# A change to a kernel

A Trainium2 kernel in Tile for eight cores. Each change is traced through the code before it is run; then its result is given, and at the end why.

## The inputs

From the reference program:

~~~python
D_MODEL = 1024
BATCH = 1
SEQ = 2048
DEPTH = 1
ATTN_HEADS = 4
ATTN_HEAD_DIM = 64
ATTN_V_DIM = 2 * ATTN_HEAD_DIM
ATTN_WIDTH = ATTN_HEADS * ATTN_V_DIM
QK_COLS = ATTN_HEADS * 2 * ATTN_HEAD_DIM
Q_BLOCK = 128
CONV_CHANNELS = D_MODEL // 2
CONV_WIDTH = 31
N_BRANCHES = 2
IN_COLS = 2 * QK_COLS + ATTN_WIDTH + 2 * CONV_CHANNELS + N_BRANCHES * D_MODEL
N_GROUPS = 4
EXPERTS_PER_GROUP = 8
N_EXPERTS = N_GROUPS * EXPERTS_PER_GROUP
EXPERT_FF = D_MODEL // 2
TOP_K = 2
MOE_BLOCK = 128
PLE_DIM = 256
EPS = 1e-6
kernel_name = "hybrid_diffattn_conformer_hmoe_block"
~~~

The reference program's inputs, by name, type and shape, before any split over the cores:

~~~text
x: bfloat16 [1, 2048, 1024]
p: bfloat16 [1, 1, 2048, 256]
norm_mix: bfloat16 [1, 1024]
w_in: bfloat16 [1, 1024, 4608]
b_conv_in: bfloat16 [1, 1024]
b_gate: bfloat16 [1, 2048]
q_norm: bfloat16 [1, 2, 64]
k_norm: bfloat16 [1, 2, 64]
lambda_q1: bfloat16 [1, 64]
lambda_k1: bfloat16 [1, 64]
lambda_q2: bfloat16 [1, 64]
lambda_k2: bfloat16 [1, 64]
subln: bfloat16 [1, 128]
w_attn_out: bfloat16 [1, 512, 1024]
conv_w: bfloat16 [1, 31, 512]
conv_b: bfloat16 [1, 512]
conv_ln_g: bfloat16 [1, 512]
conv_ln_b: bfloat16 [1, 512]
w_conv_out: bfloat16 [1, 512, 1024]
b_conv_out: bfloat16 [1, 1024]
w_o: bfloat16 [1, 1024, 1024]
norm_ffn: bfloat16 [1, 1024]
w_router_group: bfloat16 [1, 1024, 4]
b_router_group: bfloat16 [1, 4]
w_router_expert: bfloat16 [1, 1024, 32]
b_router_expert: bfloat16 [1, 32]
w1: bfloat16 [1, 32, 1024, 512]
w3: bfloat16 [1, 32, 1024, 512]
w2: bfloat16 [1, 32, 512, 1024]
norm_ple: bfloat16 [1, 1024]
w_ple_gate: bfloat16 [1, 1024, 1024]
b_ple_gate: bfloat16 [1, 1024]
w_ple_proj: bfloat16 [1, 256, 1024]
~~~

## The kernel

This version passes the check below. Parts that the changes do not touch are left out, as marked.

~~~python
import contextlib
import concourse.bass as bass
import concourse.tile as tile
from concourse import mybir
from concourse.libnrt import PhysicalAddress, get_dma_mask_from_physical, logical_to_physical_core_id
BF = mybir.dt.bfloat16
F16 = mybir.dt.float16
F32 = mybir.dt.float32
I32 = mybir.dt.int32
ALU = mybir.AluOpType
AF = mybir.ActivationFunctionType
AX = mybir.AxisListType
RG = [list(range(8))]
EPS = 1e-6
BIG = 1.0e30
NBMAX = 23
NBSTAT = 8
NBFAST = 9
PIECES = ((0, 0, 512), (0, 512, 1024), (1, 0, 256), (1, 256, 512), (1, 512, 768), (1, 768, 1024))
LNS = 8.317766166719343
def input_shard_spec():
    return {}
def kernel(tc, ins, outs):
    nc = tc.nc
    V, S, G, T, SY = nc.vector, nc.scalar, nc.gpsimd, nc.tensor, nc.sync
    st = contextlib.ExitStack()
    def pool(name, bufs=1, side=None):
        return st.enter_context(tc.sbuf_pool(name=name, bufs=bufs, side=side))
    P = pool("persist", side="left")
    small = pool("small", bufs=2, side="left")
    mm_pool = st.enter_context(tc.psum_pool(name="mm", bufs=2))
    def mm(shape, dt=F32, tag="mm"):
        return mm_pool.tile(shape, dt, name=tag, tag=tag)
# ... lines 34 to 40 left out
    ident_h = P.tile([128, 128], F16, name="ident_h")
    ident_b = P.tile([128, 128], BF, name="ident_b")
# ... lines 43 to 45 left out
    mask_q = P.tile([128, 128], BF, name="mask_q")
    G.memset(mask_q[:], 0.0)
    G.affine_select(out=mask_q[:], in_=mask_q[:], pattern=[[-1, 128]], compare_op=ALU.is_ge, fill=-BIG, base=0, channel_multiplier=1)
    mask_k = P.tile([128, 128], BF, name="mask_k")
    G.memset(mask_k[:], 0.0)
    G.affine_select(out=mask_k[:], in_=mask_k[:], pattern=[[1, 128]], compare_op=ALU.is_ge, fill=-BIG, base=0, channel_multiplier=-1)
    ones_ln = P.tile([128, 128], F16, name="ones_ln")
    G.memset(ones_ln[:], 1.0 / 512)
    ones_f = P.tile([128, 128], F16, name="ones_f")
    G.memset(ones_f[:], 1.0)
    tri = P.tile([128, 128], F16, name="tri")
    G.memset(tri[:], 0.0)
    G.affine_select(out=tri[:], in_=tri[:], pattern=[[-1, 128]], compare_op=ALU.is_ge, fill=1.0, base=0, channel_multiplier=1)
    onesrow = P.tile([1, 128], BF, name="onesrow")
    G.memset(onesrow[:], 1.0)
    iota8 = P.tile([128, 8], F32, name="iota8")
    G.iota(iota8[:], pattern=[[1, 8]], base=0, channel_multiplier=0, allow_small_or_imprecise_dtypes=True)
    iota128 = P.tile([128, 128], F16, name="iota128")
    G.iota(iota128[:], pattern=[[1, 128]], base=0, channel_multiplier=0, allow_small_or_imprecise_dtypes=True)
    tokid = P.tile([128, 16], F32, name="tokid")
    G.iota(tokid[:], pattern=[[128, 16]], base=0, channel_multiplier=1, allow_small_or_imprecise_dtypes=True)
    partb = P.tile([128, 2], F32, name="partb")
    G.iota(partb[:], pattern=[[0, 2]], base=0, channel_multiplier=1, allow_small_or_imprecise_dtypes=True)
    iota_nb = P.tile([128, NBMAX], F32, name="iota_nb")
    G.iota(iota_nb[:], pattern=[[1, NBMAX]], base=0, channel_multiplier=0, allow_small_or_imprecise_dtypes=True)
    lns = P.tile([128, 1], F32, name="lns")
    G.memset(lns[:], LNS)
    hmask = P.tile([128, 1], F32, name="hmask")
    V.tensor_scalar(out=hmask[:], in0=iota8[:, bass.ds(pid_v, 1)], scalar1=1.0, scalar2=None, op0=ALU.min)
    def rsqrt(src, n, where=None):
        where = where or small
        y = where.tile([128, n], F32, name="rsq_y", tag=f"rsq_y{n}")
        a = where.tile([128, n], F32, name="rsq_a", tag=f"rsq_a{n}")
        ti = where.tile([128, n], I32, name="rsq_i", tag=f"rsq_i{n}")
        V.tensor_scalar(out=ti[:], in0=src.bitcast(I32), scalar1=1, scalar2=None, op0=ALU.arith_shift_right)
        half = where.tile([128, n], F32, name="rsq_h", tag=f"rsq_h{n}")
        V.tensor_scalar(out=half[:], in0=src, scalar1=-0.5, scalar2=None, op0=ALU.mult)
        V.tensor_scalar(out=y[:].bitcast(I32), in0=ti[:], scalar1=-1.0, scalar2=float(0x5F3759DF), op0=ALU.mult, op1=ALU.add)
        for _ in range(2):
# ... lines 85 to 91 left out
    def mean_rstd(ss, n, inv):
        v = small.tile([128, n], F32, name="mr", tag=f"mr{n}")
        V.tensor_scalar(out=v[:], in0=ss, scalar1=inv, scalar2=EPS, op0=ALU.mult, op1=ALU.add)
        return rsqrt(v[:], n)
    def col_load(name, src, n):
        t_ = P.tile([128, n], BF, name=name + "_b")
        SY.dma_start(out=t_[:], in_=src)
        f = P.tile([128, n], F32, name=name)
        V.tensor_copy(out=f[:], in_=t_[:])
        return f
    def opened(name, bufs=1, side="right"):
        es = contextlib.ExitStack()
        return es, es.enter_context(tc.sbuf_pool(name=name, bufs=bufs, side=side))
# ... lines 105 to 111 left out
    xo = P.tile([128, 2, 1024], BF, name="xo")
    xh = E2.tile([128, 1024], BF, name="xh")
# ... lines 114 to 117 left out
    wqkv = E1.tile([128, 8, 1536], BF, name="wqkv")
# ... lines 119 to 121 left out
    w_c = LW.tile([128, 8, 1024], BF, name="w_c", tag="wbig")
    for q in range(4):
        SY.dma_start(out=w_c[:, 2 * q : 2 * q + 2, :], in_=w_in[:, 2 * q : 2 * q + 2, 1536:2560])
    KA = [K_.tile([128, 8, 128], F16, name=f"KA{b}") for b in range(2)]
    KL = [K_.tile([128, 8, 128], F16, name=f"KL{b}") for b in range(2)]
    QA = [K_.tile([128, 8, 128], F16, name=f"QA{b}") for b in range(2)]
    VV = [K_.tile([128, 8, 132], F16, name=f"VV{b}") for b in range(2)]
# ... lines 129 to 131 left out
    aG = [A.tile([128, 8, 128], F16, name=f"aG{b}") for b in range(2)]
    wAll = [P.tile([128, 8, 32], F16, name=f"wAll{b}") for b in range(2)]
    tAll = nc.dram_tensor("tAll", [2048, 1024], F16)
    recv = [nc.dram_tensor(f"recv{b}", [1024, 1024], BF) for b in range(2)]
    yds = [nc.dram_tensor(f"yd{b}", [1024, 1024], BF) for b in range(2)]
# ... lines 137 to 139 left out
    def exchange(dst, src, acq, **pat):
        sm = sems.pop(0)
        inc = cc.remote_dma_broadcast_einops(dst, src, remote_sem=sm, **pat)
        cc.wait_inc(sm, inc, acquire=[acq])
    gqb = E1.tile([128, 2, 2, 64], BF, name="gqb")
    SY.dma_start(out=gqb[:, 0], in_=ins["q_norm"][0:1].to_broadcast([128, 2, 64]))
    SY.dma_start(out=gqb[:, 1], in_=ins["k_norm"][0:1].to_broadcast([128, 2, 64]))
    gqk = E1.tile([128, 2, 64], F32, name="gqk")
    V.scalar_tensor_tensor(out=gqk[:], in0=gqb[:, 0], scalar=0.125, in1=gqb[:, 1], op0=ALU.mult, op1=ALU.mult)
    uP = E2.tile([128, 2, 8, 128], F16, name="uP")
    uH = E2.tile([128, 8, 64], F16, name="uH")
    xg = E1.tile([128, 2, 2, 8, 128], F16, name="xg")
    rq = P.tile([128, 2], F32, name="rq")
    eq = P.tile([128, 2], F32, name="eq")
    gb8 = g_mix[:].unsqueeze(2)
    for b in (0, 1, 2):
        pp = 64 if b == 2 else 128
        src = xh[0:64, :] if b == 2 else xo[:, b, :]
        ss = small.tile([128, 1], F32, name="ss", tag="ss")
        if b == 2:
            V.memset(ss[:], 1.0)
        junk = small.tile([128, 1024], F16, name="junk", tag="junk", bufs=1)
        S.activation(out=junk[0:pp, :], in_=src, func=AF.Square, accum_out=ss[0:pp, :])
        ms = small.tile([128, 1], F32, name="ms", tag="ms")
        V.tensor_scalar(out=ms[:], in0=ss[:], scalar1=1.0 / 1024, scalar2=EPS, op0=ALU.mult, op1=ALU.add)
        if b < 2:
            u = E1.tile([128, 1024], F16, name="u", tag="u", bufs=2)
            r2 = small.tile([128, 2], F32, name="r2", tag="r2")
# ... lines 168 to 175 left out
            x32 = E1.tile([128, 8, 128], F32, name="x32", tag="x32")
# ... lines 177 to 185 left out
        u = E1.tile([128, 1024], F16, name="u", tag="u", bufs=2)
        V.tensor_scalar(out=u[0:pp, :], in0=src, scalar1=r[0:pp, :], scalar2=None, op0=ALU.mult)
# ... lines 188 to 191 left out
        V.tensor_tensor(out=dst[:], in0=pt[:, :, 0:pp], in1=gb8.to_broadcast([128, 8, pp]), op=ALU.mult)
    for b in range(2):
        raw = E1.tile([128, 2, 8, 64], F32, name="raw", tag="raw")
        for c in (2, 0, 1):
# ... lines 196 to 202 left out
            else:
                vs = E1.tile([128, 4, 2, 128], F16, name="vs", tag="vs")
                for m in range(2):
                    S.activation(out=vs[:, :, m, :], in_=pv[:].rearrange("p (h v) -> p h v", h=4), func=AF.Copy, scale=rq[:, b : b + 1])
        sq = E1.tile([128, 16, 64], F16, name="sq", tag="sq")
        rawf = raw[:].rearrange("p c s d -> p (c s) d")
        S.activation(out=sq[:], in_=rawf, func=AF.Square, scale=0.25)
        ssq = small.tile([128, 16], F32, name="ssq", tag="ssq")
        V.tensor_reduce(out=ssq[:], in_=sq[:], axis=AX.X, op=ALU.add)
        V.tensor_scalar(out=ssq[:], in0=ssq[:], scalar1=0.25, scalar2=eq[:, b : b + 1], op0=ALU.mult, op1=ALU.add)
        rs = rsqrt(ssq[:], 16)
        V.tensor_tensor(out=rawf, in0=rawf, in1=rs[:].unsqueeze(2).to_broadcast([128, 16, 64]), op=ALU.mult)
        t1 = E1.tile([128, 8, 2, 64], F16, name="t1", tag="t1")
        t2 = E1.tile([128, 8, 2, 64], F16, name="t2", tag="t2")
        rq_ = raw[:, 0].rearrange("p (h m) d -> p h (m d)", m=2)
        V.tensor_tensor(out=rq_, in0=rq_, in1=gqk[:].rearrange("p m d -> p (m d)").unsqueeze(1).to_broadcast([128, 4, 128]), op=ALU.mult)
        V.tensor_copy(out=t1[:, :, 0, :], in_=raw[:, 0])
        S.activation(out=t1[:, :, 1, :], in_=raw[:, 1], func=AF.Copy)
        S.activation(out=t2[:, :, 0, :], in_=raw[:, 1], func=AF.Copy)
        V.tensor_tensor(out=t2[:, :, 1, :], in0=raw[:, 0], in1=t1[:, :, 0, :], op=ALU.subtract)
        V.memset(t1[:, :, 1, 0:1], 1.0)
        V.memset(t2[:, :, 1, 0:1], 0.0)
        t3 = E1.tile([128, 8, 64], F16, name="t3", tag="t3")
        V.tensor_tensor(out=t3[:], in0=raw[:, 1], in1=t2[:, :, 0, :], op=ALU.subtract)
        f3 = E1.tile([64, 8, 128], F16, name="f3", tag="f3")
        f1 = E1.tile([128, 8, 128], F16, name="f1", tag="f1")
        f2 = E1.tile([128, 8, 128], F16, name="f2", tag="f2")
# ... lines 230 to 240 left out
        V.tensor_copy(out=f3[:], in_=pt[0:64])
# ... lines 242 to 255 left out
    W1 = MW.tile([128, 32, 512], BF, name="W1")
    subg = col_load("subg", ins["subln"][0].rearrange("(d o) -> d o", o=1), 1)
    V.tensor_scalar(out=subg[:], in0=subg[:], scalar1=0.8, scalar2=None, op0=ALU.mult)
    lamv = E2.tile([128, 4, 64], BF, name="lamv")
    for j, n in enumerate(("lambda_q1", "lambda_k1", "lambda_q2", "lambda_k2")):
        SY.dma_start(out=lamv[:, j, :], in_=ins[n][0:1, :].to_broadcast([128, 64]))
    lprod = E2.tile([128, 2, 64], F32, name="lprod")
    V.tensor_tensor(out=lprod[:], in0=lamv[:, 0::2, :], in1=lamv[:, 1::2, :], op=ALU.mult)
    lsum = P.tile([128, 2], F32, name="lsum")
    V.tensor_reduce(out=lsum[:], in_=lprod[:], axis=AX.X, op=ALU.add)
    S.activation(out=lsum[:], in_=lsum[:], func=AF.Exp)
    nlam = P.tile([128, 1], F32, name="nlam")
    V.tensor_tensor(out=nlam[:], in0=lsum[:, 1:2], in1=lsum[:, 0:1], op=ALU.subtract)
    V.tensor_scalar(out=nlam[:], in0=nlam[:], scalar1=-0.2, scalar2=None, op0=ALU.add)
    m65 = [AW.tile([128, 4, 65], F16, name=f"m65_{j}", bufs=1) for j in range(4)]
    for j in range(4):
        G.memset(m65[j][:], 0.0)
    aS = [(A if b else AW).tile([128, 8, 128], F16, name=f"aS{b}", bufs=1) for b in range(2)]
    def keys(j, n):
        return KA[j // 8][:, j % 8 : j % 8 + n, :]
    mxs = {}
    def attn_max_row(b, i):
        g, e = divmod(i, 4)
        if e == 0:
            mxs[b, g] = AW.tile([128, 4, 4], F32, name="mx", tag="mx")
# ... lines 281 to 291 left out
        V.tensor_reduce(out=mt[:, e, 64:65], in_=mx[:, e, 0 : len(chunks)], axis=AX.X, op=ALU.max, negate=True)
    def attn_max_end(b, g):
        mt = m65[2 * b + g]
        pm = mm([128, 4, 128], F16, tag="s1")
        for e in range(4):
            T.transpose(pm[0:65, e, :], in_=mt[:, e, :], identity=ident_h[:])
        V.tensor_copy(out=QA[b][64:65, 4 * g : 4 * g + 4, :], in_=pm[64:65])
    def attn_out(b, g, visit=None):
        acc = [mm([128, 2, 132], tag="acc") for _ in range(2)]
        behind = {}
        for kb in range(8 * b + 4 * g + 4):
# ... lines 303 to 313 left out
            pT = AW.tile([128, 512], F16, name="pT", tag="pT", bufs=3)
# ... lines 315 to 317 left out
        for a in range(2):
            rl = AW.tile([128, 2, 1], F32, name="rl", tag="rl")
# ... lines 320 to 322 left out
    def attn_send(b):
        exchange(aG[b][:], aS[b][:], aG[b][:], rearrange="R p S f -> S p R f")
    aTs = {}
    def warm(a, b, n):
        if n == 0:
            return
        pw_ = mm([128, 512], tag="s2")
        for _ in range(n):
            T.matmul(pw_[:], lhsT=a, rhs=b, start=True, stop=True)
    def row_pre(b, RP, ta, th, bh):
        aGv = aG[b][:].rearrange("p (h m) v -> p h m v", m=2)
        ad = RP.tile([128, 4, 128], F32, name="ad", tag=ta, bufs=2)
        V.scalar_tensor_tensor(out=ad[:], in0=aGv[:, :, 1, :], scalar=nlam[:], in1=aGv[:, :, 0, :], op0=ALU.mult, op1=ALU.add)
        asq = RP.tile([128, 4, 128], F32, name="asq", tag=ta, bufs=2)
        S.activation(out=asq[:], in_=ad[:], func=AF.Square)
        s4 = small.tile([128, 4], F32, name="s4", tag="s4")
        V.tensor_reduce(out=s4[:], in_=asq[:], axis=AX.X, op=ALU.add)
        r4 = mean_rstd(s4[:], 4, 1.0 / 128)
        ah = RP.tile([128, 4, 128], F16, name="ah", tag=th, bufs=bh)
        scaled = V.tensor_tensor(out=ah[:], in0=ad[:], in1=r4[:].unsqueeze(2).to_broadcast([128, 4, 128]), op=ALU.mult)
        return ah, scaled
    def row_turn(b, ah):
        pt = mm([128, 4, 128], F16, tag="acc")
        for k in range(4):
            turned = T.transpose(pt[:, k, :], in_=ah[:, k, :], identity=ident_h[:])
        aT = A.tile([128, 4, 128], F16, name=f"aT{b}")
        V.tensor_scalar(out=aT[:], in0=pt[:], scalar1=subg[:], scalar2=None, op0=ALU.mult)
        aTs[b] = aT
        return turned
# ... lines 352 to 358 left out
    cw = E2.tile([31, 512], BF, name="cw")
    SY.dma_start(out=cw[:], in_=ins["conv_w"][0])
    cwT = E2.tile([128, 4, 31], F32, name="cwT")
# ... lines 362 to 364 left out
        V.tensor_copy(out=cwT[:, ct, :], in_=pt[:, 0:31])
    bci = col_load("bci", ins["b_conv_in"][0].rearrange("(k p) -> p k", p=128), 8)
    V.tensor_scalar(out=bci[:, 4:8], in0=bci[:, 4:8], scalar1=0.5, scalar2=None, op0=ALU.mult)
# ... lines 368 to 370 left out
    V.tensor_scalar(out=clg[:], in0=clg[:], scalar1=0.5, scalar2=None, op0=ALU.mult)
    V.tensor_scalar(out=clb[:], in0=clb[:], scalar1=0.5, scalar2=None, op0=ALU.mult)
    bco = col_load("bco", ins["b_conv_out"][0].rearrange("(k p) -> p k", p=128), 8)
    bg = col_load("bg", ins["b_gate"][0].rearrange("(k p) -> p k", p=128), 16)
    V.tensor_scalar(out=bg[:], in0=bg[:], scalar1=0.5, scalar2=None, op0=ALU.mult)
    sel = E2.tile([128, 32], F16, name="sel")
    with nc.allow_low_precision("sums of zeros and a one"):
        V.tensor_reduce(out=sel[:], in_=ident_h[:].rearrange("p (c m) -> p m c", m=32), axis=AX.X, op=ALU.add)
    dg = E2.tile([128, 4, 31, 32], BF, name="dg")
# ... lines 380 to 386 left out
    cT = E2.tile([128, 4, 2, 160], F16, name="cT")
    for ct in range(4):
# ... lines 389 to 395 left out
        th = E3.tile([128, 2, 160], F32, name="th", tag="th", bufs=2)
        S.activation(out=th[:], in_=pg[:], func=AF.Tanh, scale=0.5, bias=bci[:, 4 + ct : 5 + ct])
        V.tensor_scalar(out=th[:], in0=th[:], scalar1=0.5, scalar2=0.5, op0=ALU.mult, op1=ALU.add)
        V.scalar_tensor_tensor(out=cT[:, ct], in0=pa[:], scalar=bci[:, ct : ct + 1], in1=th[:], op0=ALU.add, op1=ALU.mult)
    V.tensor_scalar(out=cT[:, :, 0, 0:32], in0=cT[:, :, 0, 0:32], scalar1=hmask[:], scalar2=None, op0=ALU.mult)
    E4s, E4 = opened("e4")
    w_co = E2.tile([128, 4, 1024], BF, name="w_co")
    gta = A.tile([128, 8, 256], F16, name="gta")
    gtb = E2.tile([128, 8, 256], F16, name="gtb")
    wgs = {}
    def gate_load(gc):
        wgs[gc] = E3.tile([128, 8, 256], BF, name="wg", tag="wg", bufs=4)
        SY.dma_start(out=wgs[gc][:], in_=w_in[:, :, 2560 + gc * 256 : 2816 + gc * 256])
    def gate_chunk(gc):
        if gc not in wgs:
            gate_load(gc)
        for j in range(2):
            pg = mm([128, 256], tag="s2")
            for k in range(8):
                T.matmul(pg[:], lhsT=wgs[gc][:, k, j * 128 : (j + 1) * 128], rhs=uP[:, :, k, :], start=(k == 0), stop=(k == 7))
            i = gc * 2 + j
            S.activation(out=(gta if i < 8 else gtb)[:, i % 8, :], in_=pg[:], func=AF.Tanh, scale=0.5, bias=bg[:, i : i + 1])
# ... lines 418 to 420 left out
    w_ao = LW.tile([128, 4, 1024], BF, name="w_ao", tag="wmid")
    w_o = LW.tile([128, 8, 1024], BF, name="w_o", tag="wbig")
    SY.dma_start(out=w_ao[:], in_=ins["w_attn_out"][0].rearrange("(k p) n -> p k n", p=128))
    SY.dma_start(out=w_o[:], in_=ins["w_o"][0].rearrange("(k p) n -> p k n", p=128))
    cv = E4.tile([128, 2, 4, 256], F16, name="cv")
    for ct in range(4):
# ... lines 427 to 439 left out
        part = E4.tile([128, 4, 256], F16, name="part", tag="part", bufs=2)
# ... lines 441 to 462 left out
    mu = E4.tile([128, 2, 256], F32, name="mu")
    V.tensor_copy(out=mu[:], in_=pst[:])
    var = E4.tile([128, 256], F32, name="var")
    V.tensor_tensor(out=var[:], in0=mu[:, 0, :], in1=mu[:, 0, :], op=ALU.mult)
    V.tensor_tensor(out=var[:], in0=mu[:, 1, :], in1=var[:], op=ALU.subtract)
    V.tensor_scalar(out=var[:], in0=var[:], scalar1=0.0, scalar2=EPS, op0=ALU.max, op1=ALU.add)
    rv_ = rsqrt(var[:], 256, E4)
    xn = E4.tile([128, 4, 256], F32, name="xn")
    G.tensor_tensor(out=xn[:], in0=cv[:, 0], in1=mu[:, 0, :].unsqueeze(1).to_broadcast([128, 4, 256]), op=ALU.subtract)
    V.tensor_tensor(out=xn[:], in0=xn[:], in1=rv_[:].unsqueeze(1).to_broadcast([128, 4, 256]), op=ALU.mult)
    c2 = cv[:, 0]
    for ct in range(4):
        th = E4.tile([128, 256], F32, name="th2", tag="th2", bufs=2)
        V.tensor_scalar(out=xn[:, ct, :], in0=xn[:, ct, :], scalar1=clg[:, ct : ct + 1], scalar2=clb[:, ct : ct + 1], op0=ALU.mult, op1=ALU.add)
# ... lines 477 to 480 left out
    V.tensor_scalar(out=gtb[:], in0=gtb[:], scalar1=1.0, scalar2=None, op0=ALU.add)
    def expert_load(dst, name, n, es=range(4)):
        for e in es:
            pid_e = SY.snap(pid_sy + 8 * e)
            SY.dma_start(out=dst[:, e * n : e * n + n, :], in_=ins[name][0].rearrange("e (k p) n -> p e k n", p=128)[:, bass.ds(pid_e, 1)].rearrange("p e k n -> p (e k) n"))
    expert_load(W1, "w1", 8)
    zt = E2.tile([128, 1024], BF, name="zt")
# ... lines 488 to 490 left out
    def row_head(b, RW, tag):
        bs = slice(b * 128, (b + 1) * 128)
        mas = []
        for q in range(2):
            pa = mm([128, 4, 128])
            for d in range(4):
                for k in range(4):
                    headed[b] = T.matmul(pa[:, d, :], lhsT=w_ao[:, k, (4 * q + d) * 128 : (4 * q + d + 1) * 128], rhs=aTs[b][:, k, :], start=(k == 0), stop=(k == 3))
            ma = RW.tile([128, 4, 128], F32, name="ma", tag=tag, bufs=2)
            V.scalar_tensor_tensor(out=ma[:], in0=gta[:, 4 * q : 4 * q + 4, bs], scalar=1.0, in1=pa[:], op0=ALU.add, op1=ALU.mult)
            mas.append(ma)
        return mas
    def merge(b, mT, mas, q):
        bs = slice(b * 128, (b + 1) * 128)
        return V.tensor_tensor(out=mT[:, 4 * q : 4 * q + 4, :], in0=mas[q][:], in1=mb[:, 4 * q : 4 * q + 4, bs], op=ALU.add)
    headed = {}
    mas0 = row_head(0, AW, "ad")
    mT0 = AW.tile([128, 8, 128], F16, name="mT0", bufs=1)
    mb = A.tile([128, 8, 256], F16, name="mb")
# ... lines 510 to 513 left out
        V.scalar_tensor_tensor(out=mb[:, d, :], in0=pb[:], scalar=bco[:, d : d + 1], in1=gtb[:, d, :], op0=ALU.add, op1=ALU.mult)
# ... lines 515 to 520 left out
    W3 = MW2.tile([128, 32, 512], BF, name="W3")
    W2 = MW2.tile([128, 16, 1024], BF, name="W2")
    expert_load(W3, "w3", 8, (0, 1))
    Rs, R_ = opened("route", side="left")
    def bcast_load(name, src):
        t_ = P.tile([128, 1024], BF, name=name)
        SY.dma_start(out=t_[:], in_=src.to_broadcast([128, 1024]))
        return t_
    gffn = bcast_load("gffn", ins["norm_ffn"][0:1, :])
    gple = bcast_load("gple", ins["norm_ple"][0:1, :])
    wr = P.tile([128, 8, 36], BF, name="wr")
    SY.dma_start(out=wr[:, :, 0:4], in_=ins["w_router_group"][0].rearrange("(k p) n -> p k n", p=128))
    SY.dma_start(out=wr[:, :, 4:36], in_=ins["w_router_expert"][0].rearrange("(k p) n -> p k n", p=128))
    br = P.tile([1, 36], BF, name="br")
    SY.dma_start(out=br[:, 0:4], in_=ins["b_router_group"][0:1, :])
    SY.dma_start(out=br[:, 4:36], in_=ins["b_router_expert"][0:1, :])
    def norm_row(src, gain, dst):
        ss = small.tile([128, 2], F32, name="ss2", tag="ss3")
        junk = small.tile([128, 1024], F16, name="junk2", tag="junk", bufs=1)
        for n in range(2):
            ns = slice(n * 512, (n + 1) * 512)
            S.activation(out=junk[:, ns], in_=src[:, ns], func=AF.Square, accum_out=ss[:, n : n + 1])
        V.tensor_tensor(out=ss[:, 0:1], in0=ss[:, 0:1], in1=ss[:, 1:2], op=ALU.add)
        r = mean_rstd(ss[:, 0:1], 1, 1.0 / 1024)
        V.scalar_tensor_tensor(out=dst, in0=src, scalar=r[:], in1=gain[:], op0=ALU.mult, op1=ALU.mult)
    def row_T(src, dst):
        pt = mm([128, 8, 128], F16)
        for k in range(8):
            T.transpose(pt[:, k, :], in_=src[:, k * 128 : (k + 1) * 128], identity=ident_h[:])
        V.tensor_copy(out=dst, in_=pt[:])
    def rt(shape, name, dt=F32):
        return R_.tile(shape, dt, name=name, tag=name)
    weighed = {}
    def exp_of(x, shape):
        S.activation(out=x[:], in_=x[:], func=AF.Tanh, scale=0.5)
        den = rt(shape, "expden")
        V.tensor_scalar(out=den[:], in0=x[:], scalar1=-1.0, scalar2=1.0, op0=ALU.mult, op1=ALU.add)
        V.reciprocal(out=den[:], in_=den[:])
        V.scalar_tensor_tensor(out=x[:], in0=x[:], scalar=1.0, in1=den[:], op0=ALU.add, op1=ALU.mult)
# ... lines 560 to 564 left out
        V.tensor_reduce(out=gmax[:], in_=gl, axis=AX.X, op=ALU.max)
        gmask = rt([128, 1, 4], "gmask")
        V.tensor_tensor(out=gmask[:], in0=gl, in1=gmax[:].to_broadcast([128, 1, 4]), op=ALU.is_equal)
        gs = rt([128, 1, 4], "gs")
        V.tensor_tensor(out=gs[:], in0=gl, in1=gmax[:].to_broadcast([128, 1, 4]), op=ALU.subtract)
# ... lines 570 to 616 left out
    h = P.tile([128, 2, 1024], F32, name="h")
    L = P.tile([128, 2, 36], F32, name="L")
    w32 = P.tile([128, 2, 4, 8], F16, name="w32")
    rid = P.tile([128, 2, 2], I32, name="rid")
    routed = {}
    merges = {}
    def row_stage(b, RW, mT):
# ... lines 624 to 628 left out
        tt = RW.tile([128, 1024], F16, name="tt", tag="tt")
        norm_row(h[:, b, :], gffn, tt[:])
        exchange(tAll[b * 1024 : b * 1024 + 1024, :].rearrange("(r p) d -> p r d", r=8), tt[:], tAll[b * 1024 : b * 1024 + 1024, :], repeat="R p d -> S p R d")
        tT = RW.tile([128, 8, 128], F16, name="tT", tag="mT")
# ... lines 633 to 640 left out
    def ix(shape, name, dt=F32, b=0):
        return R_.tile(shape, dt, name=f"{name}{b}", tag=f"{name}{b}")
    oh = R_.tile([128, 16, 128], F16, name="oh")
    wv = R_.tile([128, 16], F32, name="wv")
    hitA = R_.tile([128, 2, 4, 8], F16, name="hitA")
    pos = R_.tile([128, 2, 4, 8], F32, name="pos")
    cumA = R_.tile([128, 2, 4, 8], F32, name="cumA")
    left = R_.tile([128, 4], F32, name="left")
    zer = R_.tile([128, 8], F32, name="zer")
    V.memset(zer[:], 1.0)
    def rank(b):
# ... lines 652 to 665 left out
        V.tensor_tensor(out=pos[:, b], in0=pos[:, b], in1=pw[:, 0], op=ALU.add)
        pz = ix([128, 4, 8], "pz", b=b)
        V.scalar_tensor_tensor(out=pz[:], in0=pos[:, b], scalar=1.0, in1=hit, op0=ALU.add, op1=ALU.mult)
        p8 = ix([128, 8], "p8", b=b)
        V.tensor_reduce(out=p8[:], in_=pz[:].rearrange("p g t -> p t g"), axis=AX.X, op=ALU.add)
        li = ix([128, 8], "li", I32, b=b)
        V.tensor_scalar(out=li[:], in0=p8[:], scalar1=-1.0, scalar2=None, op0=ALU.add)
        V.tensor_scalar(out=li[:], in0=li[:], scalar1=127, scalar2=None, op0=ALU.bitwise_and)
        lo = ix([128, 8], "lo", F16, b=b)
        V.tensor_copy(out=lo[:], in_=li[:])
        return lo, at_pe
    def one_hot(b, lo):
        V.tensor_tensor(out=oh[:, 8 * b : 8 * b + 8, :], in0=iota128[:].unsqueeze(1).to_broadcast([128, 8, 128]), in1=lo[:].unsqueeze(2).to_broadcast([128, 8, 128]), op=ALU.is_equal)
    gidx = P.tile([128, NBMAX], I32, name="gidx")
    wsl = P.tile([128, NBMAX], F32, name="wsl")
    sidx = P.tile([128, NBMAX], I32, name="sidx")
    sidx1 = P.tile([128, NBMAX], I32, name="sidx1")
    ctl = P.tile([128, NBMAX - NBSTAT + 2], I32, name="ctl")
    def place(blk, bs, j0, nb, tag):
        nt = 8 * len(bs)
        ts = slice(8 * bs[0], 8 * bs[0] + nt)
        hi = ix([128, len(bs), 8], "hi" + tag)
        for b in range(len(bs)):
            V.tensor_reduce(out=hi[:, b], in_=blk[:, b].rearrange("p g t -> p t g"), axis=AX.X, op=ALU.add)
        hif = hi[:].rearrange("p b t -> p (b t)")
        ohh = ix([128, nt, nb], "ohh" + tag)
        V.tensor_tensor(out=ohh[:], in0=iota_nb[:, 1 : 1 + nb].unsqueeze(1).to_broadcast([128, nt, nb]), in1=hif.unsqueeze(2).to_broadcast([128, nt, nb]), op=ALU.is_equal)
        vals = ix([128, nt, 2, nb], "vals" + tag, F16)
        V.tensor_tensor(out=vals[:, :, 0, :], in0=ohh[:], in1=tokid[:, ts].unsqueeze(2).to_broadcast([128, nt, nb]), op=ALU.mult)
        V.tensor_tensor(out=vals[:, :, 1, :], in0=ohh[:], in1=wv[:, ts].unsqueeze(2).to_broadcast([128, nt, nb]), op=ALU.mult)
        pidx = mm([128, 2, nb])
        for t_ in range(nt):
            at_pe = T.matmul(pidx[:], lhsT=oh[:, ts.start + t_, :], rhs=vals[:, t_, :, :], start=(t_ == 0), stop=(t_ == nt - 1))
        js = slice(j0, j0 + nb)
        V.tensor_copy(out=gidx[:, js], in_=pidx[:, 0, :])
        V.tensor_copy(out=wsl[:, js], in_=pidx[:, 1, :])
        sidf = ix([128, nb], "sidf" + tag)
        V.tensor_scalar(out=sidf[:], in0=wsl[:, js], scalar1=0.0, scalar2=8192.0, op0=ALU.is_equal, op1=ALU.mult)
        V.tensor_tensor(out=sidf[:], in0=sidf[:], in1=pidx[:, 0, :], op=ALU.add)
        placed = V.tensor_copy(out=sidx[:, js], in_=sidf[:])
        if len(bs) > 1:
            low = ix([128, nb], "low" + tag)
            V.tensor_scalar(out=low[:], in0=sidf[:], scalar1=1024.0, scalar2=16384.0, op0=ALU.is_lt, op1=ALU.mult)
            V.scalar_tensor_tensor(out=low[:], in0=sidf[:], scalar=-1024.0, in1=low[:], op0=ALU.add, op1=ALU.add)
            V.tensor_copy(out=sidx1[:, js], in_=low[:])
        return at_pe, placed
    def index_early():
        inb = ix([128, 4, 8], "inb", F16)
        V.scalar_tensor_tensor(out=inb[:], in0=pos[:, 0], scalar=127.5, in1=hitA[:, 0], op0=ALU.is_lt, op1=ALU.mult)
        blk = ix([128, 1, 4, 8], "be")
        V.tensor_tensor(out=blk[:, 0], in0=inb[:], in1=iota_nb[:, 1:5].unsqueeze(2).to_broadcast([128, 4, 8]), op=ALU.mult)
        placed = place(blk, (0,), 0, 4, "e")
        V.tensor_tensor(out=hitA[:, 0], in0=hitA[:, 0], in1=inb[:], op=ALU.subtract)
        V.tensor_scalar(out=pos[:, 0], in0=pos[:, 0], scalar1=-128.0, scalar2=None, op0=ALU.add)
        V.tensor_scalar(out=left[:], in0=cumA[:, 0, :, 7], scalar1=-128.0, scalar2=0.0, op0=ALU.add, op1=ALU.max)
        return placed[0].ins
    def index_first():
        blk = ix([128, 2, 4, 8], "bs")
        V.scalar_tensor_tensor(out=blk[:], in0=pos[:], scalar=127.5, in1=hitA[:], op0=ALU.is_lt, op1=ALU.mult)
        for b in range(2):
            V.tensor_tensor(out=blk[:, b], in0=blk[:, b], in1=iota_nb[:, 1:5].unsqueeze(2).to_broadcast([128, 4, 8]), op=ALU.mult)
        return place(blk, (0, 1), 4, 4, "s")
    def index_rest():
        nd = NBMAX - NBSTAT
        cnti = ix([128, 4], "cnti", I32)
        V.tensor_scalar(out=cnti[:], in0=cumA[:, 1, :, 7], scalar1=-1.0, scalar2=0.0, op0=ALU.add, op1=ALU.max)
        V.tensor_scalar(out=cnti[:], in0=cnti[:], scalar1=7, scalar2=None, op0=ALU.arith_shift_right)
        nblk = ix([128, 4], "nblk")
        V.tensor_copy(out=nblk[:], in_=cnti[:])
        eblk = ix([128, 4], "eblk")
        V.tensor_tensor_scan(out=eblk[:], data0=zer[:, 0:4], data1=nblk[:], initial=0.0, op0=ALU.mult, op1=ALU.add)
        V.tensor_copy(out=ctl[:, nd : nd + 1], in_=eblk[:, 3:4])
        big = ix([128, 4], "big")
        V.tensor_scalar(out=big[:], in0=left[:], scalar1=128.0, scalar2=None, op0=ALU.is_gt)
        most = ix([128, 1], "most")
        V.tensor_reduce(out=most[:], in_=big[:], axis=AX.X, op=ALU.max)
        V.tensor_copy(out=ctl[:, nd + 1 : nd + 2], in_=most[:])
        bx = ix([128, 4], "bx")
        V.tensor_tensor(out=bx[:], in0=eblk[:], in1=nblk[:], op=ALU.subtract)
        bi = ix([128, 2, 4, 8], "bi", I32)
        V.tensor_copy(out=bi[:], in_=pos[:])
        V.tensor_scalar(out=bi[:], in0=bi[:], scalar1=7, scalar2=None, op0=ALU.arith_shift_right)
        bf = ix([128, 2, 4, 8], "bf")
        V.tensor_copy(out=bf[:], in_=bi[:])
        ge = ix([128, 2, 4, 8], "ge")
        V.scalar_tensor_tensor(out=ge[:], in0=bf[:], scalar=1.0, in1=hitA[:], op0=ALU.min, op1=ALU.mult)
        for b in range(2):
            V.tensor_tensor(out=bf[:, b], in0=bf[:, b], in1=bx[:].unsqueeze(2).to_broadcast([128, 4, 8]), op=ALU.add)
        V.tensor_tensor(out=bf[:], in0=bf[:], in1=ge[:], op=ALU.mult)
        place(bf, (0, 1), NBSTAT, nd, "r")
        eg = ix([128, 3, nd], "eg")
        V.tensor_tensor(out=eg[:], in0=iota_nb[:, 0:nd].unsqueeze(1).to_broadcast([128, 3, nd]), in1=eblk[:, 0:3].unsqueeze(2).to_broadcast([128, 3, nd]), op=ALU.is_ge)
        egs = ix([128, nd], "egs")
        V.tensor_reduce(out=egs[:], in_=eg[:].rearrange("p g n -> p n g"), axis=AX.X, op=ALU.add)
        V.tensor_copy(out=ctl[:, 0:nd], in_=egs[:])
    RW0s, RW0 = opened("rw0")
    row_stage(0, RW0, mT0)
    RW0s.close()
    with tc.issue_after(merged.ins):
        for gc in range(6, 8):
            attn_max_row(1, gc)
    attn_max_end(1, 1)
    attn_out(1, 0, {6: lambda: merges[0].ins})
    XSs, XS = opened("xs", side="left")
    def gather(j, tag="xs", bufs=3):
        rows = tAll[0:1024, :] if j < 4 else tAll[:, :]
        xs = (MP if tag == "xs_f" else XS).tile([128, 1024], F16, name="xs", tag=tag, bufs=bufs)
        G.indirect_dma_start(out=xs[:], out_offset=None, in_=rows, in_offset=bass.IndirectOffsetOnAxis(ap=gidx[:, j : j + 1], axis=0))
        return xs
    firsts = []
    def lists():
        lo, at_pe = rank(0)
        one_hot(0, lo)
        return at_pe.ins
    def fetch():
        at_pe = index_early()
        firsts.extend(gather(f) for f in range(3))
        return at_pe
    pps = [xo[:, 0, :], aG[0][:].rearrange("p s v -> p (s v)").bitcast(BF)]
# ... lines 785 to 790 left out
    attn_send(1)
    with tc.issue_after(attn_last.ins):
        for k in range(2):
            pt = mm([128, 256], BF)
# ... lines 795 to 804 left out
    Ks.close()
    MPs, MP = opened("mp", bufs=2)
    PL1s, PL1 = opened("ple1")
    bpg = PL1.tile([128, 1024], BF, name="bpg")
    SY.dma_start(out=bpg[:], in_=ins["b_ple_gate"][0:1, :].to_broadcast([128, 1024]))
    class Block:
        def __init__(self, j, xs, ytag="ys", ybufs=2, halves=None):
            self.halves = halves or ((0,) if j < 4 else (0, 1) if j < NBSTAT else (1,))
            self.j, self.xs, self.ytag, self.ybufs = j, xs, ytag, ybufs
        def turn(self):
            first = self.ytag == "ys"
            self.xT = MP.tile([128, 8, 128], F16, name="xT", tag="xT" if first else "xT_f", bufs=2 if first else 1)
            pt = mm([128, 8, 128], F16, tag="acc")
            for k in range(8):
                at = T.transpose(pt[:, k, :], in_=self.xs[:, k * 128 : (k + 1) * 128], identity=ident_h[:])
            V.tensor_copy(out=self.xT[:], in_=pt[:])
            return at
        def up(self, between=None):
            j, xT = self.j, self.xT
            tag = "mm" if j >= 4 and j % 2 == 0 else "s1"
            self.pa = mm([128, 4, 128], tag=tag)
            self.pb = mm([128, 4, 128], tag=tag)
            if j >= NBSTAT:
                self.ev = T.value_load(ctl[0:1, j - NBSTAT : j - NBSTAT + 1], min_val=0, max_val=3)
            after = None
            for W, ps in ((W1, self.pa), (W3, self.pb)):
                if between and W is W3:
                    after = between(at_pe.ins)
                if j < NBSTAT:
                    for f in range(4):
                        for k in range(8):
                            with tc.issue_after(after) if after else contextlib.nullcontext():
                                at_pe = T.matmul(ps[:, f, :], lhsT=W[:, j % 4 * 8 + k, f * 128 : (f + 1) * 128], rhs=xT[:, k, :], start=(k == 0), stop=(k == 7))
                else:
                    for k in range(8):
                        T.matmul(ps[:], lhsT=xT[:, k, :], rhs=W[:, bass.ds(self.ev * 8 + k, 1), :], start=(k == 0), stop=(k == 7))
        def act(self):
            sa = MP.tile([128, 4, 128], F16, name="sa", tag="sa")
            S.activation(out=sa[:], in_=self.pa[:], func=AF.Silu)
            self.hd = MP.tile([128, 4, 128], F16, name="hd", tag="hd")
            V.tensor_tensor(out=self.hd[:], in0=self.pb[:], in1=sa[:], op=ALU.mult)
        def turn_h(self):
            if self.j < NBSTAT:
                self.hT = self.hd
                return
            ph = mm([128, 4, 128], F16, tag="acc")
            for k in range(4):
                T.transpose(ph[:, k, :], in_=self.hd[:, k, :], identity=ident_h[:])
            self.hT = MP.tile([128, 4, 128], F16, name="hT", tag="hT")
            V.tensor_copy(out=self.hT[:], in_=ph[:])
        def down(self):
            j, hT = self.j, self.hT
            ys = MP.tile([128, 1024], BF, name="ys", tag=self.ytag, bufs=self.ybufs)
            for n in range(2):
                ns = slice(n * 512, (n + 1) * 512)
                py = mm([128, 512], tag="s2")
                for k in range(4):
                    wk = W2[:, j % 4 * 4 + k, ns] if j < NBSTAT else W2[:, bass.ds(self.ev * 4 + k, 1), ns]
                    T.matmul(py[:], lhsT=hT[:, k, :], rhs=wk, start=(k == 0), stop=(k == 3))
                S.activation(out=ys[:, ns], in_=py[:], func=AF.Copy, scale=wsl[:, j : j + 1])
            with tc.issue_after(w_sent.ins) if j == 0 else contextlib.nullcontext():
                for b in self.halves:
                    rows = (sidx, sidx1)[b][:, j : j + 1]
                    G.indirect_dma_start(out=yds[b][:, :], out_offset=bass.IndirectOffsetOnAxis(ap=rows, axis=0), in_=ys[:], in_offset=None, bounds_check=1023, oob_is_err=False)
    blocks = [Block(f, xs) for f, xs in enumerate(firsts)]
    G.tensor_copy(out=W2[:, 0, 0:1], in_=blocks[1].xs[:, 0:1])
    for W, n, es in ((W3, 8, (2, 3)), (W2, 4, (1, 2, 3))):
        for e in es:
            G.tensor_copy(out=W[:, n * e, 0:1], in_=aG[1][:, 0, 0:1])
    expert_load(W2, "w2", 4, (0,))
    expert_load(W3, "w3", 8, (2,))
    expert_load(W2, "w2", 4, (1,))
    expert_load(W3, "w3", 8, (3,))
    expert_load(W2, "w2", 4, (2, 3))
    def ple_gather(b, PL2):
        yg = []
        for c in range(2):
            one = PL2.tile([128, 1024], BF, name="yg", tag=f"yg{b}{c}", bufs=1)
            got = G.indirect_dma_start(out=one[:], out_offset=None, in_=recv[b][:, :], in_offset=bass.IndirectOffsetOnAxis(ap=rid[:, b, c : c + 1], axis=0))
            yg.append(one)
        return yg, got
    def ple(b, yg, obs, PL2):
        ss = small.tile([128, 2], F32, name="ss3", tag="ss3")
        junk = small.tile([128, 1024], F16, name="junk3", tag="junk", bufs=1)
        hn = PL2.tile([128, 1024], BF, name="hn", tag="hn")
        hnT = PL2.tile([128, 8, 128], BF, name="hnT", tag="hnT")
        if b:
            G.tensor_tensor(out=h[:, b, :], in0=h[:, b, :], in1=yg[0][:], op=ALU.add)
        else:
            for n in range(2):
                ns = slice(n * 512, (n + 1) * 512)
                V.tensor_tensor(out=h[:, b, ns], in0=h[:, b, ns], in1=yg[0][:, ns], op=ALU.add)
        warm(yg[0][:, 0:128], yg[0][:, 0:512], 8 + 14 * b)
        for n in range(2):
            ns = slice(n * 512, (n + 1) * 512)
            V.tensor_tensor(out=h[:, b, ns], in0=h[:, b, ns], in1=yg[1][:, ns], op=ALU.add)
            V.tensor_tensor(out=hn[:, ns], in0=h[:, b, ns], in1=gple[:, ns], op=ALU.mult)
            S.activation(out=junk[:, ns], in_=h[:, b, ns], func=AF.Square, accum_out=ss[:, n : n + 1])
# ... lines 903 to 908 left out
        for q, (c0, c1) in enumerate((c0, c1) for w, c0, c1 in PIECES if w == b):
            pz = mm([128, c1 - c0], tag=("mm", "s1")[q % 2])
            for k in range(8):
                T.matmul(pz[:], lhsT=hnT[:, k, :], rhs=wpg[:, k, c0:c1], start=(k == 0), stop=(k == 7))
            gz = PL2.tile([128, c1 - c0], F32, name="gz", tag=f"gz{b}{c0}")
# ... lines 914 to 916 left out
            ob = PL2.tile([128, c1 - c0], BF, name="ob", tag=f"ob{b}{c0}")
            V.tensor_tensor(out=ob[:], in0=gz[:], in1=h[:, b, c0:c1], op=ALU.add)
            obs.append(ob)
    def add(j):
        blocks.append(Block(j, gather(j)))
    blocks[0].turn()
    blocks[1].turn()
    add(3)
    ah1, summed1 = row_pre(1, MP, "ys", "sa", 2)
    def row_second(at):
        with tc.issue_after(at):
            mas = row_head(1, MP, "ys")
        mT1 = RW1.tile([128, 8, 128], F16, name="mT1", tag="mT")
        for q in range(2):
            merge(1, mT1, mas, q)
        mTs.append(mT1)
        return headed[1].ins
    mTs = []
    for j in range(NBSTAT):
        if j == 3:
            ranked = []
            def rank_second(at):
                with tc.issue_after(at):
                    lo1, pe_rank = rank(1)
                one_hot(1, lo1)
                ranked.append(lo1)
                return pe_rank.ins
            blocks[3].up(rank_second)
            blocks[2].turn_h()
            blocks[2].down()
            pe_place, v_place = index_first()
            for f in (4, 5, 6):
                add(f)
            G.tensor_copy(out=wpg[:, 0, 0:1], in_=blocks[6].xs[:, 0:1])
            SY.dma_start(out=wpg[:], in_=wpg_in)
        if j == 4:
            blocks[4].turn()
            blocks[5].turn()
            index_rest()
        if j == 1:
            RW1s, RW1 = opened("rw1")
            with tc.issue_after(turned2.ins):
                turned2 = row_turn(1, ah1)
            blocks[1].up(row_second)
        elif j != 3:
            blocks[j].up()
        with tc.issue_after(v_place.ins) if j == 3 else tc.issue_after(summed1.ins) if j == 0 else contextlib.nullcontext():
            blocks[j].act()
        if j == 1:
            row_stage(1, RW1, mTs[0])
            RW1s.close()
            w_sent = cc.last_trigger
            wpg = LW.tile([128, 8, 1024], BF, name="wpg", tag="wbig")
            wpg_in = ins["w_ple_gate"][0].rearrange("(k p) n -> p k n", p=128)
        if j + 2 < NBFAST and j not in (2, 3):
            with tc.issue_after(merges[1].ins) if j == 1 else tc.issue_after(summed1.ins) if j == 0 else contextlib.nullcontext():
                turned2 = blocks[j + 2].turn()
        if j >= 4 and j + 3 <= NBFAST:
            add(j + 3)
        if j and j != 3:
            with tc.issue_after(pe_place.ins) if j == 4 else contextlib.nullcontext():
                blocks[j - 1].turn_h()
                blocks[j - 1].down()
    blocks[NBSTAT - 1].turn_h()
    blocks[NBSTAT - 1].down()
    nd = NBMAX - NBSTAT
    nbt = nc.values_load(ctl[0:1, nd : nd + 1], min_val=0, max_val=nd)
    over = nc.values_load(ctl[0:1, nd + 1 : nd + 2], min_val=0, max_val=1)
    def late(js, xs=None, halves=None):
        for j in js:
            one = Block(j, xs or gather(j, "xs_f", 1), "ys_f", 1, halves)
            for step in (one.turn, one.up, one.act, one.turn_h, one.down):
                step()
    with tc.If(over > 0):
        late([NBSTAT], halves=(0,))
        with tc.If(nbt > 1):
            late(range(NBSTAT + 1, NBSTAT + 3), halves=(0,))
            with tc.If(nbt > 3):
                late(range(NBSTAT + 3, NBMAX), halves=(0,))
    def give_back(b, cs):
        sm = sems.pop(0)
        inc = cc.remote_dma_broadcast_einops(
            recv[b][:, cs].rearrange("(R a) d -> R a d", R=8),
            yds[b][:, cs].rearrange("(S a) d -> S a d", S=8),
            remote_sem=sm,
            rearrange="R S a d -> S R a d",
        )
        return lambda: cc.wait_inc(sm, inc, acquire=[recv[b][:, cs]])
    back0 = give_back(0, slice(0, 1024))
    blocks[NBSTAT].up()
    blocks[NBSTAT].act()
    blocks[NBSTAT].turn_h()
    blocks[NBSTAT].down()
    with tc.If(nbt > NBFAST - NBSTAT):
        late([NBFAST], blocks[NBFAST].xs)
        with tc.If(nbt > NBFAST - NBSTAT + 1):
            late(range(NBFAST + 1, NBFAST + 3))
            with tc.If(nbt > NBFAST - NBSTAT + 3):
                late(range(NBFAST + 3, NBMAX))
    XSs.close()
    Rs.close()
    MW2s.close()
    MWs.close()
    OGs, OG = opened("og", side="left")
    PL2 = OG
    back0()
    yg0, _ = ple_gather(0, PL2)
    give_back(1, slice(0, 1024))()
    yg1, _ = ple_gather(1, PL2)
    ygs = [yg0, yg1]
    CCs.close()
    ogs = [OG.tile([128, 8, c1 - c0], BF, name=f"og{b}{c0}") for b, c0, c1 in PIECES]
    with tc.collective(replica_groups=RG, shared_outs=[og[:] for og in ogs], sems=len(PIECES)) as cc2:
        obs = []
        for b in range(2):
            ple(b, ygs[b], obs, PL2)
        for arm in tc.SwitchCoreId([mybir.EngineType.Pool], n=128):
            rank = arm.logical % 8
# ... lines 1035 to 1045 left out
            if rank == 0:
                inc = sum(bin(get_dma_mask_from_physical(logical_to_physical_core_id(first + r), to.phys)).count("1") for r in range(8))
                for sm, og in zip(cc2.sems, ogs):
                    cc2.wait_inc(sm, inc, acquire=[og[:]])
        with tc.If(SY.partition_id() == 0):
            for og, (b, c0, c1) in zip(ogs, PIECES):
                for q in range(2):
# ... lines 1053 to 1063 left out
~~~

## The check

Each version is built for the chip and then run in the instruction-level simulator with its race detector on. The run must end, and the outputs must be finite and agree with the reference within bounds. A version can fail by a data race, a semaphore race, a deadlock, NaN or inf, wrong values, a read of memory that it has not written, or a refusal by the build. The simulator fills memory that was never written with NaN and refuses most reads of bytes that still belong to an earlier tile. Tile gives a tile its slot at its first write; tiles of one tag take their slots in the order in which the code first writes them, while other ready work may be reordered; a deadlock over slots is found when the kernel is built.

## Change 1, to the kernel above

~~~diff
--- before.py
+++ after.py
@@ -718,6 +718,11 @@
         V.tensor_tensor(out=hitA[:, 0], in0=hitA[:, 0], in1=inb[:], op=ALU.subtract)
         V.tensor_scalar(out=pos[:, 0], in0=pos[:, 0], scalar1=-128.0, scalar2=None, op0=ALU.add)
         V.tensor_scalar(out=left[:], in0=cumA[:, 0, :, 7], scalar1=-128.0, scalar2=0.0, op0=ALU.add, op1=ALU.max)
+        big = ix([128, 4], "big")
+        V.tensor_scalar(out=big[:], in0=left[:], scalar1=128.0, scalar2=None, op0=ALU.is_gt)
+        most = ix([128, 1], "most")
+        V.tensor_reduce(out=most[:], in_=big[:], axis=AX.X, op=ALU.max)
+        V.tensor_copy(out=ctl[:, NBMAX - NBSTAT + 1 : NBMAX - NBSTAT + 2], in_=most[:])
         return placed[0].ins
     def index_first():
         blk = ix([128, 2, 4, 8], "bs")
@@ -735,11 +740,6 @@
         eblk = ix([128, 4], "eblk")
         V.tensor_tensor_scan(out=eblk[:], data0=zer[:, 0:4], data1=nblk[:], initial=0.0, op0=ALU.mult, op1=ALU.add)
         V.tensor_copy(out=ctl[:, nd : nd + 1], in_=eblk[:, 3:4])
-        big = ix([128, 4], "big")
-        V.tensor_scalar(out=big[:], in0=left[:], scalar1=128.0, scalar2=None, op0=ALU.is_gt)
-        most = ix([128, 1], "most")
-        V.tensor_reduce(out=most[:], in_=big[:], axis=AX.X, op=ALU.max)
-        V.tensor_copy(out=ctl[:, nd + 1 : nd + 2], in_=most[:])
         bx = ix([128, 4], "bx")
         V.tensor_tensor(out=bx[:], in0=eblk[:], in1=nblk[:], op=ALU.subtract)
         bi = ix([128, 2, 4, 8], "bi", I32)
@@ -876,10 +876,10 @@
     expert_load(W2, "w2", 4, (1,))
     expert_load(W3, "w3", 8, (3,))
     expert_load(W2, "w2", 4, (2, 3))
-    def ple_gather(b, PL2):
+    def ple_gather(b, PL2, tag=None):
         yg = []
         for c in range(2):
-            one = PL2.tile([128, 1024], BF, name="yg", tag=f"yg{b}{c}", bufs=1)
+            one = PL2.tile([128, 1024], BF, name="yg", tag=tag or f"yg{b}{c}", bufs=2 if tag else 1)
             got = G.indirect_dma_start(out=one[:], out_offset=None, in_=recv[b][:, :], in_offset=bass.IndirectOffsetOnAxis(ap=rid[:, b, c : c + 1], axis=0))
             yg.append(one)
         return yg, got
@@ -931,6 +931,11 @@
             merge(1, mT1, mas, q)
         mTs.append(mT1)
         return headed[1].ins
+    def late(js, xs=None, halves=None):
+        for j in js:
+            one = Block(j, xs or gather(j, "xs_f", 1), "ys_f", 1, halves)
+            for step in (one.turn, one.up, one.act, one.turn_h, one.down):
+                step()
     mTs = []
     for j in range(NBSTAT):
         if j == 3:
@@ -947,6 +952,10 @@
             pe_place, v_place = index_first()
             for f in (4, 5, 6):
                 add(f)
+            over = nc.values_load(ctl[0:1, NBMAX - NBSTAT + 1 : NBMAX - NBSTAT + 2], min_val=0, max_val=1)
+            with tc.If(over > 0):
+                index_rest()
+                late(range(NBSTAT, NBMAX), halves=(0,))
             G.tensor_copy(out=wpg[:, 0, 0:1], in_=blocks[6].xs[:, 0:1])
             SY.dma_start(out=wpg[:], in_=wpg_in)
         if j == 4:
@@ -981,18 +990,6 @@
     blocks[NBSTAT - 1].down()
     nd = NBMAX - NBSTAT
     nbt = nc.values_load(ctl[0:1, nd : nd + 1], min_val=0, max_val=nd)
-    over = nc.values_load(ctl[0:1, nd + 1 : nd + 2], min_val=0, max_val=1)
-    def late(js, xs=None, halves=None):
-        for j in js:
-            one = Block(j, xs or gather(j, "xs_f", 1), "ys_f", 1, halves)
-            for step in (one.turn, one.up, one.act, one.turn_h, one.down):
-                step()
-    with tc.If(over > 0):
-        late([NBSTAT], halves=(0,))
-        with tc.If(nbt > 1):
-            late(range(NBSTAT + 1, NBSTAT + 3), halves=(0,))
-            with tc.If(nbt > 3):
-                late(range(NBSTAT + 3, NBMAX), halves=(0,))
     def give_back(b, cs):
         sm = sems.pop(0)
         inc = cc.remote_dma_broadcast_einops(
@@ -1007,6 +1004,8 @@
     blocks[NBSTAT].act()
     blocks[NBSTAT].turn_h()
     blocks[NBSTAT].down()
+    back0()
+    yg0, _ = ple_gather(0, MP, "xT")
     with tc.If(nbt > NBFAST - NBSTAT):
         late([NBFAST], blocks[NBFAST].xs)
         with tc.If(nbt > NBFAST - NBSTAT + 1):
@@ -1019,8 +1018,6 @@
     MWs.close()
     OGs, OG = opened("og", side="left")
     PL2 = OG
-    back0()
-    yg0, _ = ple_gather(0, PL2)
     give_back(1, slice(0, 1024))()
     yg1, _ = ple_gather(1, PL2)
     ygs = [yg0, yg1]
~~~

### Trace

**Step 1. The diff, hunk by hunk.**
- `index_early`: gains `big`, `most` (pool `R_`, tags `big0`, `most0`) and a write of `ctl[:, 16:17]`.
- `index_rest`: loses those lines; it still writes `ctl` columns 0 to 15.
- `ple_gather`: takes an optional `tag`, with `bufs=2` when given.
- `late`: its definition moves above the block loop.
- Loop, `j == 3`: `over` is read, then `with tc.If(over > 0): index_rest(); late(range(NBSTAT, NBMAX), halves=(0,))`. This touches PSUM tags `acc`, `mm`, `s1`, `s2` and MP tags `xs_f`, `xT_f`, `sa`, `hd`, `hT`, `ys_f`.
- The old `over` block after the loop goes.
- `back0()` and `ple_gather(0, MP, "xT")` move ahead of the `nbt` Ifs; the old pair after `opened("og")` goes.

**Step 2. Who writes `ctl[:, 16]` before `over` reads it?** `nd = 23 - 8 = 15`, `ctl` has `23 - 8 + 2 = 17` columns, and `NBMAX - NBSTAT + 1 = 16` is the last. `index_early` writes it from `left`, which the line just above writes from `cumA[:, 0, :, 7]`. `cumA` of half 0 comes from `rank(0)`, partly left out, as the passing `left` line needs it too. `fetch` calls `index_early` before `firsts` is used, so the write precedes the read at `j == 3`. The new operands are fp32 and int32 SBUF tiles on VectorE, with a free-axis reduction, which are legal there. This closes on `most` being copied into column 16.

**Step 3. Can `index_rest` run at `j == 3`, and then again at `j == 4`?** It reads `pos`, `hitA`, `cumA[:, 1, :, 7]`, `left`, `oh` and `wv`. Half 1 comes from `rank_second`, passed to `blocks[3].up`, and `one_hot(1, lo1)` follows inside it. `index_first()` is also called before the If. Does a second run see altered inputs? The body writes `cnti`, `nblk`, `eblk`, `bx`, `bi`, `bf`, `ge`, `eg`, `egs`, `ctl` and the lists at columns 8 to 22. `pos` and `hitA` are only read. The second run therefore gives the same bytes, and its one-slot tags reuse the first run's slots once those tiles are read out.

**Step 4. Does dropping the nested `nbt` tests change values?** All of `j = 8..22` now run when `over` is set. In a block past the filled ones, `wsl` is 0, so `sidf` is 8192 and `bounds_check=1023` drops every row. A list value of 0 still gathers row 0 of `tAll`, which is in range and was received by `row_stage(1)` at `j == 1`. The expert number is a sum of three comparisons, at most 3. Values hold here.

**Step 5. Which PSUM slots are held when the If is entered?** The code order at `j == 3` is `blocks[3].up(rank_second)`, `blocks[2].turn_h()`, `blocks[2].down()`, `index_first()`, three `add`s, the If, and only after the whole branch `blocks[j].act()`. In `up`, `tag = "mm" if j >= 4 and j % 2 == 0 else "s1"`, so block 3 takes `s1`. `pa` and `pb` are `[128, 4, 128]` fp32, 2 KiB per partition, one bank each. The pool is `bufs=2`, so `s1` has two slots and block 3 holds both. Their last readers are `S.activation(out=sa[:], in_=self.pa[:], ...)` and `V.tensor_tensor(out=self.hd[:], in0=self.pb[:], ...)` in `act`, written after the If.

**Step 6. Does the If body need `s1`?** First trip, `j = 8`: `pt` on `acc`, `pa` and `pb` on `mm`. The `mm` tiles of `index_first` and of `index_rest` (`pidx`) are evacuated by then by their own VectorE copies, so this trip finds slots. Second trip, `j = 9`: odd, so `pa` and `pb` are on `s1`. Their first matmul needs a slot that only block 3's `act` can free. A middle trip (`j = 15`) and others at odd `j` ask for the same.

**Step 7. Could block 3's `act` be scheduled ahead of the If and free them?** It is not inside the If, and its inputs do not depend on it: `issue_after(v_place.ins)` points at `index_first`, before the If. But `act` first writes `sa = MP.tile(..., tag="sa")`. The If body's `one.act` writes tiles of the same tag `sa` fifteen times, earlier in the code. Tiles of one tag are first written in code order, so block 3's `sa` comes after those of `j = 8..22`; `hd` is tied in the same way. The If is scheduled as one unit, with nothing from outside interleaved. So the If waits for `s1`, `s1` waits for block 3's `act`, and that `act` waits for the If's `sa` tiles. This is a closed cycle, independent of the runtime value of `over`, since slots are assigned at build.

**Step 8. Was this cycle absent in the old placement?** There the If came after `blocks[NBSTAT - 1].down()`, when `act` of blocks 0 to 7 had already been written and both `s1` slots had been read out by block 7's `act`. The cycle comes from the move.

**Step 9. Remaining: `yg0` in MP tag `xT`.** `xT` is 8 × 128 fp16, 2048 bytes; `yg` is 1024 bf16, 2048 bytes. The two slots last hold the `xT` of blocks 7 and 8, and block 8's `up` is written before the gather. Later `late` blocks use `xT_f`, so nothing asks for `xT` again while `yg0` lives. The `back0()` wait with `acquire=[recv[b][:, cs]]` still precedes the gather. Whether MP stays open until `ple` is partly in left-out lines; no printed line closes it earlier.

**Step 10. Remaining: `yds[0]` contents at `give_back(0)`.** The half-0 writes of `late` and of blocks 0 to 7 precede it in code, and the DRAM tensor is named as its source. Half 1's `late` blocks use default halves `(1,)`, writing `yds[1]` before `give_back(1)`. This holds.

**Step 11. Weighing.** The data moves hold up: the flag has a writer, the list pass can be repeated, and the moved gather reuses slots of equal size. The slot cycle over `s1` and `sa` at `j == 3` is met first, while the kernel is being built, and it exists on every schedule. The forecast is a deadlock found at build.

Verdict before the run: it deadlocks (chance of passing: 6 in 100).

### Result

The version deadlocked.

~~~text
concourse.bass_interp.DeadlockException: Deadlock detected!
Tile s1_3397 (needed by I-3252, BassTileConditionalBlock from kernel.py::956) is waiting for a slot of tag 's1' (without tag= or offset=, a tile's tag is its name) of pool 'mm' (bufs=2); all of that tag's slots are held by s1_3080, s1_3081.
Tile xs_4517 (needed by I-4520, InstDMACopy from kernel.py::773) is waiting for a slot of tag 'xs' (without tag= or offset=, a tile's tag is its name) of pool 'xs' (bufs=3); all of that tag's slots are held by xs_3226, xs_3230, xs_3234.
If the tiles on a line above must be live at the same time, raise bufs= for their tag or give some of them another tag.
Core 0, ins I-4351, InstActivation from kernel.py::843 deadlocked waiting for instruction I-4322, InstActivation from kernel.py::843 to start in instruction I-4351
Core 0, ins I-4353, InstTensorTensor from kernel.py::845 deadlocked waiting for instruction I-4351, InstActivation from kernel.py::843 to complete in instruction I-4353
Core 0, ins I-4353, InstTensorTensor from kernel.py::845 deadlocked waiting for instruction I-4324, InstTensorTensor from kernel.py::845 to start in instruction I-4353
Core 0, ins I-4356, InstMatmult from kernel.py::819 deadlocked waiting for instruction I-4326, InstMatmult from kernel.py::852 to start in instruction I-4356
Core 0, ins I-4357, InstMatmult from kernel.py::819 deadlocked waiting for instruction I-4356, InstMatmult from kernel.py::819 to start in instruction I-4357
Core 0, ins I-4357, InstMatmult from kernel.py::819 deadlocked waiting for instruction I-4326, InstMatmult from kernel.py::852 to start in instruction I-4357
Core 0, ins I-4358, InstMatmult from kernel.py::819 deadlocked waiting for instruction I-4356, InstMatmult from kernel.py::819 to start in instruction I-4358
Core 0, ins I-4359, InstMatmult from kernel.py::819 deadlocked waiting for instruction I-4356, InstMa
~~~

## Trying a fix

Steps 5 to 7 found it: `s1_3080` and `s1_3081` are block 3's `pa` and `pb`; `s1_3397` is wanted inside the If, I-3252. I-4351, block 3's `act`, waits behind I-4322, the last late `act`. The repair writes that `act` before the If.

~~~diff
--- before.py
+++ after.py
@@ -953,8 +953,4 @@
             for f in (4, 5, 6):
                 add(f)
-            over = nc.values_load(ctl[0:1, NBMAX - NBSTAT + 1 : NBMAX - NBSTAT + 2], min_val=0, max_val=1)
-            with tc.If(over > 0):
-                index_rest()
-                late(range(NBSTAT, NBMAX), halves=(0,))
             G.tensor_copy(out=wpg[:, 0, 0:1], in_=blocks[6].xs[:, 0:1])
             SY.dma_start(out=wpg[:], in_=wpg_in)
@@ -972,4 +968,9 @@
         with tc.issue_after(v_place.ins) if j == 3 else tc.issue_after(summed1.ins) if j == 0 else contextlib.nullcontext():
             blocks[j].act()
+        if j == 3:
+            over = nc.values_load(ctl[0:1, NBMAX - NBSTAT + 1 : NBMAX - NBSTAT + 2], min_val=0, max_val=1)
+            with tc.If(over > 0):
+                index_rest()
+                late(range(NBSTAT, NBMAX), halves=(0,))
         if j == 1:
             row_stage(1, RW1, mTs[0])
~~~

Block 3's `act` now reads both `s1` tiles out before the If, and its `sa` precedes the late ones. The `xs` wait should go too, since the turn of block 4 no longer stands behind a stuck If. New risk: block 3's `hd` stays live until its `down`, leaving the late blocks one of two `hd` slots; each frees its own in `turn_h`, so one suffices. A fault hidden in the repeated `index_rest` or the early `yg0` gather remains possible. Chance of passing: 66 in 100.

The patched version deadlocked.

~~~text
concourse.bass_interp.DeadlockException: Deadlock detected!
Tile hd_3363 (needed by I-3258, BassTileConditionalBlock from kernel.py::972) is waiting for a slot of tag 'hd' (without tag= or offset=, a tile's tag is its name) of pool 'mp' (bufs=2); only 1 of that tag's slots is held (by hd_3242), but this control-flow block can't start until as many are free as its body uses.
Tile xs_4517 (needed by I-4520, InstDMACopy from kernel.py::773) is waiting for a slot of tag 'xs' (without tag= or offset=, a tile's tag is its name) of pool 'xs' (bufs=3); all of that tag's slots are held by xs_3226, xs_3230, xs_3234.
If the tiles on a line above must be live at the same time, raise bufs= for their tag or give some of them another tag.
Core 0, ins I-4356, InstMatmult from kernel.py::819 deadlocked waiting for instruction I-4332, InstMatmult from kernel.py::852 to start in instruction I-4356
[cut]
~~~

### A second try, on top of the first

The first patch fell short: the `s1` cycle is gone, but its forecast that one free `hd` slot would do was wrong. `hd_3363` is needed by the If, I-3258, and `hd_3242` holds one of the two `hd` slots. The message says that the block starts only when as many are free as its body uses. The body's fifteen `act` calls use both. `hd_3242` is block 3's `hd`: for `j < NBSTAT` `turn_h` keeps it as `hT`, and `blocks[3].down()` is written at `j == 4`, after the If. So each waits for the other: that `down` first writes a tile of tag `s2`, as the body's `down` calls do earlier in the code. I-4356, a transpose of block 4's `turn`, stands behind I-4332 of the body, and the `xs` line follows from that. The rest is cut. A repair must end block 3 before the If; that needs no extra SBUF, unlike another tag.

~~~diff
--- before.py
+++ after.py
@@ -969,4 +969,7 @@
             blocks[j].act()
         if j == 3:
+            with tc.issue_after(pe_place.ins):
+                blocks[3].turn_h()
+                blocks[3].down()
             over = nc.values_load(ctl[0:1, NBMAX - NBSTAT + 1 : NBMAX - NBSTAT + 2], min_val=0, max_val=1)
             with tc.If(over > 0):
@@ -984,8 +987,7 @@
         if j >= 4 and j + 3 <= NBFAST:
             add(j + 3)
-        if j and j != 3:
-            with tc.issue_after(pe_place.ins) if j == 4 else contextlib.nullcontext():
-                blocks[j - 1].turn_h()
-                blocks[j - 1].down()
+        if j and j not in (3, 4):
+            blocks[j - 1].turn_h()
+            blocks[j - 1].down()
     blocks[NBSTAT - 1].turn_h()
     blocks[NBSTAT - 1].down()
~~~

Block 3's `hd` is now read out by its own `down` before the If, so both slots come free. The body's other shared tags, `sa`, `acc`, `mm`, `s1` and `s2`, have their earlier printed readers before the If too; `xT_f`, `ys_f`, `xs_f` and `hT` have no earlier holder. `down` still runs once per block, in the same order. What remains is a fault that the deadlock hid, in the second `index_rest` or the early `yg0`. Chance of passing: 76 in 100.

The patched version passed the check.

The two deadlocks and this pass together bear out that block 3's reads of `s1` and `hd` must be written before this If as tagged; whether the `over` branch ran is not shown, and the patched version was not run on a chip. It cures the fault and keeps the change, but block 3's `down` no longer follows block 4's `up`. "A repair must end block 3 before the If" is too strong: a separate `hd` tag for the late blocks would also free the slot, given room.

## Why change 1 failed

Two rules decide the case. The check's text gives the first: tiles of one tag are first written in code order, so a reader that first writes a tag of the If waits behind it. The second run's message gives the other: a control-flow block starts only when as many slots of a tag are free as its body uses. It is therefore not enough that each trip could live with one slot. Before the change the If stood after `blocks[NBSTAT - 1].down()`, where blocks 0 to 7 had ended and both `s1` and both `hd` slots were free.

On a chip. The build stops while the instructions are being ordered, so no program exists and nothing reaches a chip.

The trace in hindsight. Steps 5 to 7 decided it and hold: tag `s1`, its two slots and the order of `sa`. The trace spoke of single trips waiting for a slot; the second run shows that the whole If waits at its start. It did not foresee that at `j == 3`, once `act` is written first, `hd` blocks the If as well, nor the secondary `xs` line.

One clause of step 4 is false: row 0 of `tAll` lies in the first 1024 rows, which `row_stage(0, RW0, mT0)` received, not `row_stage(1)` at `j == 1`. That row is in range and its exchange comes earlier in the code, so the step's conclusion stands. One clause of step 3 is false too: after the change `index_rest` no longer reads `left`, since its one printed use there moved to `index_early`; the step's conclusion does not need it.

The doubt of step 9 about `yg0` in tag `xT` is settled by the patched version, which keeps those lines and passed. That run bears out step 10 on `yds[0]` too, but for the writes of `late` under `over` only if the inputs set it, which is not shown. Step 2 leaned on `rank`, partly left out. That repeating `index_rest` gives the same bytes is argued from the code.

To carry over. When a conditional block moves between a tile's write and its last reader, list the slots of each tag held at that point, and compare the free ones with all that the tiles made in the block's body use, since it starts only when that many are free. Then check whether the reader's own tags are first written later in the code than those of the block.
